# A change to a kernel

A Trainium2 kernel in Tile. Each change is traced through the code before it is run; then its result is given, and at the end why.

## The inputs

From the reference program:

~~~python
D_MODEL = 1024
BATCH = 1
SEQ = 1024
DEPTH = 1
POOL_GROUPS = 4
POOL_WINDOWS = (2, 4, 8, 16)
POOL_GROUP_W = 128
POOL_W = POOL_GROUPS * POOL_GROUP_W
POOL_OUT_GROUP_W = D_MODEL // POOL_GROUPS
ATTN_HEADS = 16
HEAD_DIM = 64
ATTN_W = ATTN_HEADS * HEAD_DIM
Q_BLOCK = 128
N_BRANCH = 2
IN_W = POOL_W + 3 * ATTN_W + ATTN_HEADS + N_BRANCH * D_MODEL
PEER_HEADS = 8
N_KEYS = 128
N_EXPERTS = N_KEYS * N_KEYS
PEER_HALF = 128
PEER_KEY_DIM = 2 * PEER_HALF
PEER_TOPK = 16
TOK_CHUNK = 128
N_MOD = 6
EPS = 1e-6
NEG_INF = -1e30
kernel_name = "hybrid_pool_fox_peer_adaln_block"
_drawn_inputs = setup_inputs
def setup_inputs(seed: int = 0) -> dict:
    key = jax.random.key(seed)
    ks = jax.random.split(key, 20)
    nrm = jax.random.normal
    d = D_MODEL
    x = nrm(ks[0], (BATCH, SEQ, d), jnp.float32)
    c = nrm(ks[1], (BATCH, d), jnp.float32)
    w_mod = nrm(ks[2], (DEPTH, d, N_MOD * d), jnp.float32) * (0.5 * d ** -0.5)
    b_mod = nrm(ks[3], (DEPTH, N_MOD * d), jnp.float32) * 0.02
    norm1_g = 1.0 + 0.02 * nrm(ks[4], (DEPTH, d), jnp.float32)
    w_in = nrm(ks[5], (DEPTH, d, IN_W), jnp.float32) * d ** -0.5
    b_f = jax.random.uniform(ks[6], (DEPTH, ATTN_HEADS), jnp.float32, 1.0, 4.0)
    w_pool = nrm(ks[7], (DEPTH, POOL_GROUPS, POOL_GROUP_W, POOL_OUT_GROUP_W), jnp.float32) * POOL_GROUP_W ** -0.5
    pool_scale = 1.0 + 0.02 * nrm(ks[8], (DEPTH, d), jnp.float32)
    w_out = nrm(ks[9], (DEPTH, d, d), jnp.float32) * d ** -0.5
    norm2_g = 1.0 + 0.02 * nrm(ks[10], (DEPTH, d), jnp.float32)
    peer_w_query = nrm(ks[11], (DEPTH, d, PEER_HEADS * PEER_KEY_DIM), jnp.float32) * d ** -0.5
    peer_sub_keys = nrm(ks[12], (DEPTH, PEER_HEADS, 2, N_KEYS, PEER_HALF), jnp.float32) * PEER_HALF ** -0.5
    peer_u = nrm(ks[13], (DEPTH, N_EXPERTS, d), jnp.float32) * d ** -0.5
    peer_v = nrm(ks[14], (DEPTH, N_EXPERTS, d), jnp.float32) * PEER_HEADS ** -0.5
    final_g = 1.0 + 0.02 * nrm(ks[15], (d,), jnp.float32)
    return {"x": x, "c": c, "w_mod": w_mod, "b_mod": b_mod, "norm1_g": norm1_g,
            "w_in": w_in, "b_f": b_f, "w_pool": w_pool, "pool_scale": pool_scale,
            "w_out": w_out, "norm2_g": norm2_g, "peer_w_query": peer_w_query,
            "peer_sub_keys": peer_sub_keys, "peer_u": peer_u, "peer_v": peer_v,
            "final_g": final_g}
def setup_inputs(seed=0):
    import zlib
    import numpy as np
    out = dict(_drawn_inputs(seed))
    spreads = {}
    factors = {'norm1_g': 5.014, 'pool_scale': 19.243, 'norm2_g': 31.448, 'final_g': 7.76}
    for name, (base, spread) in spreads.items():
        noise = np.random.default_rng([zlib.crc32(name.encode()), seed]).standard_normal(out[name].shape)
        drawn = base * np.exp(spread * noise) if base else spread * noise
        out[name] = __import__('jax').numpy.asarray(drawn.astype(out[name].dtype))
    for name, factor in factors.items():
        out[name] = (out[name] * factor).astype(out[name].dtype)
    return out
~~~

## The kernel

This version passes the check below. Parts that the changes do not touch are left out, as marked.

~~~python
from contextlib import ExitStack
import concourse.bass as bass
import concourse.tile as tile
from concourse import mybir
from concourse._compat import with_exitstack
F = mybir.dt.float32
R = mybir.dt.float32r
BF = mybir.dt.bfloat16
I32 = mybir.dt.int32
U32 = mybir.dt.uint32
AF = mybir.ActivationFunctionType
OP = mybir.AluOpType
AX = mybir.AxisListType
S = 1024
D = 1024
NCH = 8
HEADS = 16
PH = 8
TOPK = 16
WINDOWS = (2, 4, 8, 16)
EPS = 1e-6
NEG = -1e30
PHASES = ((0, 256), (256, 512), (768, 256))
DT0, DT1 = 1, 6
ND = (DT1 - DT0) * 128
NH = ND // 2
NC16 = ND // 16
GBUFS = 5
GSTEP = 1.46
CHW = 3.0
GC = 1.0
WX = (0, 0, 0)
RATES = (0.4, 1.2, 0.6)
WL = ((1, 4), (0, 1), (0, 1))
C_U, C_Q, C_K, C_V, C_F, C_GA, C_GB = 0, 4, 12, 20, 28, 29, 37
@with_exitstack
def block_kernel(ctx: ExitStack, tc: tile.TileContext, I, out, dbg=None):
    nc = tc.nc
    PS = bass.MemoryType.PSUM
    cst = ctx.enter_context(tc.tile_pool(name="cst", bufs=1))
    dram = ctx.enter_context(tc.tile_pool(name="dram", bufs=1, space=bass.MemoryType.DRAM))
    psum = ctx.enter_context(tc.tile_pool(name="psum", bufs=1, space=PS))
    sel = ctx.enter_context(tc.tile_pool(name="sel", bufs=1))
    gp = ctx.enter_context(tc.tile_pool(name="gp", bufs=1))
    W = {"i": 0, "m": 0}
    bg = {"todo": [], "credit": 0.0, "rate": 1.0}
    def tick(us):
        bg["credit"] += us * bg["rate"]
        while bg["todo"] and bg["credit"] > 0:
            cost = next(bg["todo"][0], None)
            if cost is None:
                bg["todo"].pop(0)
            else:
                bg["credit"] -= cost
        bg["credit"] = min(bg["credit"], 0.0)
    def drain(n=0):
        while len(bg["todo"]) > n:
            for _ in bg["todo"][0]:
                pass
            bg["todo"].pop(0)
    def z_tile(name="z"):
        return psum.tile([128, 512], F, name=name, tag="z", bufs=2)
    bank = {"n": 0, "free": True}
    def g_tile(name="G"):
        return psum.tile([128, 512], F, name=name, tag="G", bufs=1)
    def s_tile(name="s"):
        bank["n"] += 1
        if bank["free"] and bank["n"] % 3 == 0:
            return g_tile(name)
        return psum.tile([128, 512], F, name=name, tag="s", bufs=2)
    def pt_tile(name="pt"):
        return psum.tile([128, 512], F, name=name, tag="pt", bufs=2)
    def o_tile(name="o"):
        return psum.tile([128, 512], F, name=name, tag="o", bufs=1)
    ones = cst.tile([128, 128], F, name="ones")
    nc.vector.memset(ones, 1.0)
    ident = cst.tile([128, 128], F, name="ident")
    nc.gpsimd.affine_select(ident, ones, pattern=[[-1, 128]], compare_op=OP.is_equal, fill=0.0,
                            base=0, channel_multiplier=1)
    identb = cst.tile([128, 128], BF, name="identb")
# ... lines 81 to 84 left out
    maskb = cst.tile([128, 128], BF, name="maskb")
    nc.vector.tensor_copy(maskb, ones)
    iota = cst.tile([128, 128], F, name="iota")
    nc.gpsimd.iota(iota, pattern=[[1, 128]], base=0, channel_multiplier=0,
                   allow_small_or_imprecise_dtypes=True)
    epsc = cst.tile([128, 1], F, name="epsc")
    nc.vector.memset(epsc, EPS)
    corr = cst.tile([128, 4, 16], F, name="corr")
# ... lines 93 to 96 left out
    g1c = cst.tile([128, 8], F, name="g1c")
    g2c = cst.tile([128, 8], F, name="g2c")
    psc = cst.tile([128, 8], F, name="psc")
    bfc = cst.tile([16, 1], F, name="bfc")
    bm = cst.tile([128, 48], F, name="bm")
    modc = cst.tile([128, 48], F, name="modc")
    mts = cst.tile([48, 128], F, name="mts")
    uhist = cst.tile([128, 4, 16], F, name="uhist")
    nc.vector.memset(uhist, 0.0)
    flast = cst.tile([16, 1], F, name="flast")
# ... lines 107 to 109 left out
    modr = dram.tile([48, 128], F, name="modr")
    Fd = dram.tile([16, 2, S], F, name="Fd")
    kdh, kdl, vdh, vdl = {}, {}, {}, {}
    x1d = [dram.tile([128, D], F, name=f"x1d{t}") for t in range(8)]
    h2d = [dram.tile([128, D], F, name=f"h2d{t}") for t in range(8)]
    h2dT = [dram.tile([128, 8, ND], F, name=f"h2dT{x}") for x in range(2)]
    Gd = dram.tile([16, 128, NC16, 128], F, name="Gd")
    idx = {}
    gate = {}
    pairT = {}
    sh1, sc1, gt1, sh2, sc2, gt2 = (modc[:, 8 * i:8 * i + 8] for i in range(6))
    rs8 = cst.tile([128, 8], F, name="rs8")
    def mod_cols(mp, cb, lo, hi, bias=True):
        for i in range(lo, hi):
            wm = mp.tile([128, D], F, name="wm", tag="wm", bufs=4)
            d = nc.sync.dma_start(wm, I["w_mod"][i * 128:(i + 1) * 128, :])
            if lo >= 16:
                tc.keep_in_program_order(d)
            nc.vector.scalar_tensor_tensor(wm, wm, 1.0, cb, op0=OP.mult, op1=OP.mult,
                                           accum_out=modc[:, i:i + 1])
        if bias:
            nc.vector.tensor_add(modc[:, lo:hi], modc[:, lo:hi], bm[:, lo:hi])
    def mod_first(mp, cb):
        m2 = modc[:, 0:16].rearrange("p (a k) -> p k a", a=2)
        b2 = bm[:, 0:16].rearrange("p (a k) -> p k a", a=2)
        for k in range(8):
            mod_cols(mp, cb, k, k + 1, False)
            mod_cols(mp, cb, 8 + k, 9 + k, False)
            nc.vector.tensor_add(m2[:, k], m2[:, k], b2[:, k])
            nc.vector.scalar_tensor_tensor(sc1[:, k:k + 1], sc1[:, k:k + 1], 1.0, g1c[:, k:k + 1],
                                           op0=OP.add, op1=OP.mult)
    def rstd_rest(mp):
        ss = cst.tile([128, 6], F, name="ssr")
        for i in range(6):
            xt = mp.tile([128, D], F, name="wm", tag="wm", bufs=4)
            nc.sync.dma_start(xt, I["x"][(i + 2) * 128:(i + 3) * 128, :])
            nc.scalar.activation(xt, xt, AF.Square, accum_out=ss[:, i:i + 1])
            yield 1.0
        nc.scalar.activation(ss, ss, AF.Sqrt, scale=1.0 / D, bias=epsc)
        nc.vector.reciprocal(rs8[:, 2:8], ss)
    def mod_rest(mp, cb):
        nc.sync.dma_start(g2c, I["norm2_g"])
        for i in range(16, 48):
            yield 2.0
            mod_cols(mp, cb, i, i + 1)
        nc.vector.scalar_tensor_tensor(sc2, sc2, 1.0, g2c, op0=OP.add, op1=OP.mult)
    def mod_rows():
        mt = pt_tile("mt")
        nc.tensor.transpose(mt[:48, :128], modc, ident)
        nc.scalar.activation(mts, mt[:48, :128], AF.Copy)
        nc.sync.dma_start(modr, mts)
    def mod_row(i):
        return modr[8 * i:8 * i + 8, :].rearrange("a b -> (a b)").partition_broadcast(128)
    def rms(src, kind):
        ss = cst.tile([128, 4], F, name="ss", tag="ss" + kind, bufs=2)
        for h in range(2):
            junk = s_tile("junk")
            nc.scalar.activation(junk, src[:, h * 512:h * 512 + 512], AF.Square, accum_out=ss[:, h:h + 1])
        nc.vector.tensor_add(ss[:, 2:3], ss[:, 0:1], ss[:, 1:2])
        nc.scalar.activation(ss[:, 3:4], ss[:, 2:3], AF.Sqrt, scale=1.0 / D, bias=epsc)
        nc.vector.reciprocal(ss[:, 3:4], ss[:, 3:4])
        return ss[:, 3:4]
    def mv(dst, src):
        fix = lambda a: a.bitcast(F) if a.dtype == R else a
        nc.sync.dma_start(fix(dst), fix(src))
    def split(hi, lo, src, eng_lo):
        nc.scalar.activation(hi, src, AF.Copy)
        eng_lo.tensor_tensor(lo, src, hi.bitcast(F), op=OP.subtract)
    wcount = [0, (1, 1)]
    def wl_eng():
        wcount[0] += 1
        on_dve, per = wcount[1]
        return nc.vector if wcount[0] % per < on_dve else nc.gpsimd
    def load_w(src, eng=None):
        wr = W["p"].tile([128, 8, 128], F, name="wr", tag="wr", bufs=2)
        nc.sync.dma_start(wr, src)
        W["i"] = (W["i"] + 1) % (W["n"] + W["m"])
        wp, n = (W["p"], W["n"]) if W["i"] < W["n"] else (W["x"], W["m"])
        wh = wp.tile([128, 8, 128], R, name="wh", tag="wh", bufs=n)
        wl = wp.tile([128, 8, 128], R, name="wl", tag="wl", bufs=n)
        split(wh, wl, wr, eng or wl_eng())
        return wh, wl
    def w_row(name):
        return W["p"].tile([128, 8, 128], F, name=name, tag="wr", bufs=2).rearrange("p a b -> p (a b)")
    def mm3(ps, ah, al, bh, bl, start, stop):
        nc.tensor.matmul(ps, ah, bh, start=start, stop=False)
        nc.tensor.matmul(ps, ah, bl, start=False, stop=False)
        nc.tensor.matmul(ps, al, bh, start=False, stop=stop)
    class Ph:
        pass
    def tpool(name, side):
        return tc.alloc_tile_pool(name=name, bufs=1, side=side, reuse_waits="tile")
    def head(p):
        c = Ph()
        c.p = p
        c.t0, c.n = PHASES[p]
        c.NQ, c.qb0 = c.n // 128, c.t0 // 128
        c.KL = c.t0 + c.n
        c.near = "right" if p % 2 == 0 else "left"
        c.far = "left" if p % 2 == 0 else "right"
        c.big = tpool(f"big{p}", c.near)
        c.pooled, c.res = {}, {}
        n = c.n
        def tile_(tag, bufs=1, dt=F, w=None):
            if tag == "full" and w is None:
                return tile_(tag, bufs, dt, n + 16)[:, :n]
            return c.big.tile([128, w or n], dt, name=tag, tag=tag, bufs=bufs)
        def p_tile(name):
            return c.big.tile([128, D], F, name=name, tag="P", bufs=4)
        c.tile, c.p_tile = tile_, p_tile
        c.xs = []
        for i in range(c.NQ):
            xt = p_tile("xt")
            nc.sync.dma_start(xt, I["x"][c.t0 + i * 128:c.t0 + (i + 1) * 128, :])
            rs = rs8[:, c.qb0 + i:c.qb0 + i + 1] if p else rms(xt, "a")
            nc.vector.tensor_scalar(xt, xt, rs, None, op0=OP.mult)
            c.xs.append(xt)
        return c
    def to_T(c, tiles, sc, sh, th, tl, src):
        wh, wl = load_w(src)
        z = z_tile()[:, :c.n]
        def mm(k):
            mm3(z, wh[:, k], wl[:, k], th[:, k], tl[:, k], k == 0, k == 7)
        for k in range(8):
# ... lines 234 to 236 left out
            full = c.tile("full", 3)
# ... lines 238 to 244 left out
    def head2(c):
        n, t0 = c.n, c.t0
        c.hTh = c.big.tile([128, 8, n], R, name="hTh", tag="A")
        c.hTl = c.big.tile([128, 8, n], R, name="hTl", tag="B")
        z = to_T(c, c.xs, sc1, sh1, c.hTh, c.hTl, I["w_in"][C_F])
        zf, e1 = (c.tile("full", 3)[:16] for _ in range(2))
        nc.scalar.activation(zf, z[:16], AF.Identity, bias=bfc)
        nc.scalar.activation(e1, zf, AF.Abs)
        nc.scalar.activation(e1, e1, AF.Exp, scale=-1.0)
        nc.scalar.activation(e1, e1, AF.Ln, bias=1.0)
        nc.vector.scalar_tensor_tensor(e1, zf, 0.0, e1, op0=OP.min, op1=OP.subtract)
        nc.vector.tensor_tensor_scan(zf, e1, e1, flast, op0=OP.add, op1=OP.bypass)
        nc.vector.tensor_copy(flast, zf[:, n - 1:n])
        nc.vector.tensor_scalar(e1, zf, -1.0, None, op0=OP.mult)
        fhl = c.big.tile([48, n], R, name="fhl", tag="fhl", bufs=1)
        fh, fl = fhl[0:16], fhl[32:48]
        split(fh, fl, e1, nc.vector)
        mv(Fd[:, 0, t0:t0 + n], fh)
        mv(Fd[:, 1, t0:t0 + n], fl)
        if dbg and "F" in dbg:
            nc.sync.dma_start(dbg["F"][:, t0:t0 + n], zf)
    def proj(c, src, xh, xl):
        wh, wl = load_w(src)
        z = z_tile()[:, :c.n]
        for k in range(8):
            mm3(z, wh[:, k], wl[:, k], xh[:, k], xl[:, k], k == 0, k == 7)
        tick(24 * c.n * 0.00043)
        return z
    def u_unit(c, j):
        g, n = j // 2, c.n
        if j % 2:
            return
        w = WINDOWS[g]
        z = proj(c, I["w_in"][C_U + g], c.hTh, c.hTl)
        u = c.p_tile("u")[:, :n + 16]
        nc.vector.tensor_copy(u[:, :16], uhist[:, g, :])
        nc.scalar.activation(u[:, 16:], z, AF.Copy)
        nc.vector.tensor_copy(uhist[:, g, :], u[:, n:n + 16])
        cur, step = u, 1
        while step < w:
            nx = c.tile("full", 3, w=n + 16)
            b0 = 2 * step - 1
            nc.vector.tensor_add(nx[:, b0:], cur[:, b0:], cur[:, b0 - step:n + 16 - step])
            cur, step = nx, step * 2
        if c.p == 0:
            nc.vector.tensor_mul(cur[:, 16:32], cur[:, 16:32], corr[:, g, :])
        pl = c.tile("full", 3)
        nc.vector.scalar_tensor_tensor(pl, cur[:, 16:], 1.0 / w, u[:, 16:], op0=OP.mult, op1=OP.subtract)
        ph = c.tile("plh", 1, R)
        plo = c.tile("pll", 1, R)
        split(ph, plo, pl, nc.vector)
        wr = w_row("wpr")[:, :256]
        nc.sync.dma_start(wr, I["w_pool"][g])
        wh = c.big.tile([128, 256], R, name="wph", tag="wph", bufs=1)
        wl = c.big.tile([128, 256], R, name="wpl", tag="wpl", bufs=1)
        split(wh, wl, wr, nc.gpsimd)
        c.pooled[g] = (ph, plo, wh, wl)
    def g_unit(c, j):
        n = c.n
        z = proj(c, I["w_in"][C_GA + j], c.hTh, c.hTl)
        sA = c.tile("sA", 1)
        nc.scalar.activation(sA, z, AF.Sigmoid)
        z2 = proj(c, I["w_in"][C_GB + j], c.hTh, c.hTl)
        sB = c.tile("sB", 1)
        nc.scalar.activation(sB, z2, AF.Sigmoid)
        ph, plo, wh, wl = c.pooled[j // 2]
        E = slice((j % 2) * 128, (j % 2) * 128 + 128)
        z3 = z_tile()[:, :n]
        mm3(z3, wh[:, E], wl[:, E], ph, plo, True, True)
        nc.vector.scalar_tensor_tensor(sA, z3, psc[:, j:j + 1], sA, op0=OP.mult, op1=OP.mult)
        c.res[j] = (sA, sB)
    def phase(c, nxt):
        p, t0, n, NQ, qb0, KL, big = c.p, c.t0, c.n, c.NQ, c.qb0, c.KL, c.big
        wcount[1] = WL[p]
        hTh, hTl = c.hTh, c.hTl
# ... lines 320 to 323 left out
        def m_tile(tag, bufs=1, dt=F):
            return kq.tile([128, n], dt, name=tag, tag=tag, bufs=bufs)
        KS1, KS2, QS1, QS2 = {}, {}, {}, {}
        for a in range(2):
            lo = slice(64, 128) if a == 0 else slice(0, 64)
            KS1[a] = kq.tile([128, KL], R, name=f"ks1_{a}")
            KS2[a] = kq.tile([128, KL], R, name=f"ks2_{a}")
            nc.gpsimd.memset(KS2[a][lo].bitcast(F), 0.0)
            for s in range(2):
                QS1[s, a] = kq.tile([128, n], R, name=f"qs1_{s}{a}")
                QS2[s, a] = kq.tile([128, n], R, name=f"qs2_{s}{a}")
                nc.gpsimd.memset(QS2[s, a][lo].bitcast(F), 1.0)
        VH = kq.tile([128, KL // 128, 128], R, name="vh")
        VL = kq.tile([128, KL // 128, 128], R, name="vl")
        yd = [[dram.tile([128, n], F, name=f"yd{p}_{j}_{x}") for x in range(2)] for j in range(8)]
        def q_unit(j):
            s = j % 2
            z = proj(c, I["w_in"][C_Q + j], hTh, hTl)
            for a in range(2):
                H = slice(a * 64, a * 64 + 64)
                L = slice(64 - a * 64, 128 - a * 64)
                nc.scalar.activation(QS1[s, a][H], z[H], AF.Copy, scale=0.125)
                nc.scalar.activation(QS2[s, a][H], z[H], AF.Copy, scale=0.125)
                nc.vector.scalar_tensor_tensor(QS1[s, a][L], z[H], 0.125, QS1[s, a][H].bitcast(F),
                                               op0=OP.mult, op1=OP.subtract)
        def k_unit(j):
            z = proj(c, I["w_in"][C_K + j], hTh, hTl)
            T = slice(t0, t0 + n)
            for a in range(2):
                H = slice(a * 64, a * 64 + 64)
                L = slice(64 - a * 64, 128 - a * 64)
# ... lines 355 to 359 left out
                if not last:
                    kh = dram.tile([64, n], F, name=f"kdh{p}_{j}{a}")
                    kl = dram.tile([64, n], F, name=f"kdl{p}_{j}{a}")
# ... lines 363 to 365 left out
                for pp, (pt0, pn) in enumerate(PHASES[:p]):
                    TT = slice(pt0, pt0 + pn)
# ... lines 368 to 370 left out
        def v_unit(j):
            z = proj(c, I["w_in"][C_V + j], hTh, hTl)
            vt = c.tile("full", 3)
            nc.scalar.activation(vt, z, AF.Copy)
            pv = pt_tile()[:, :n]
            for i in range(NQ):
                nc.tensor.transpose(pv[:, i * 128:(i + 1) * 128], vt[:, i * 128:(i + 1) * 128], ident)
            B = slice(qb0, qb0 + NQ)
            pv3 = pv.rearrange("p (k e) -> p k e", k=NQ)
            split(VH[:, B], VL[:, B], pv3, nc.vector)
            if not last:
                vh = dram.tile([128, NQ, 128], F, name=f"vdh{p}_{j}")
                vl = dram.tile([128, NQ, 128], F, name=f"vdl{p}_{j}")
                vdh[p, j], vdl[p, j] = vh, vl
                mv(vh, VH[:, B])
                mv(vl, VL[:, B])
            for pp, (pt0, pn) in enumerate(PHASES[:p]):
                BB = slice(pt0 // 128, (pt0 + pn) // 128)
                mv(VH[:, BB], vdh[pp, j])
                mv(VL[:, BB], vdl[pp, j])
        def att_units(j):
            s = j % 2
            num = m_tile("num", 1)
            rb = m_tile("den", 1)
            dn = mi.tile([128, NQ, 2, 2], F, name="dn", tag="dn", bufs=2)
            units = []
            def s_part(a, q, Pt):
                i = qb0 + q
                Lk = (i + 1) * 128
                Q = slice(q * 128, q * 128 + 128)
                parts = [(c, min(c + 512, Lk)) for c in range(0, Lk, 512)]
                mx = mi.tile([128, 2], F, name="mx", tag="mx", bufs=4)
                tiles = []
                for x, (c0, c1) in enumerate(parts):
                    sp = s_tile()
                    w = c1 - c0
                    dg = c1 == Lk
                    nc.tensor.matmul(sp[:, :w], QS1[s, a][:, Q], KS1[a][:, c0:c1], start=True, stop=False)
                    nc.tensor.matmul(sp[:, :w], QS2[s, a][:, Q], KS2[a][:, c0:c1], start=False, stop=not dg)
                    if dg:
                        nc.tensor.matmul(sp[:, w - 128:w], identb, maskb, start=False, stop=True)
                    nc.vector.tensor_reduce(mx[:, x:x + 1], sp[:, :w], axis=AX.X, op=OP.max, negate=True)
                    tiles.append(sp)
                if len(parts) == 2:
                    nc.vector.tensor_tensor(mx[:, 0:1], mx[:, 0:1], mx[:, 1:2], op=OP.min)
                for x, ((c0, c1), sp) in enumerate(zip(parts, tiles)):
                    nc.scalar.activation(Pt[:, c0:c1], sp[:, :c1 - c0], AF.Exp, bias=mx[:, 0:1],
                                         accum_out=dn[:, q, a, x:x + 1])
                if len(parts) == 2:
                    nc.vector.tensor_add(dn[:, q, a, 0:1], dn[:, q, a, 0:1], dn[:, q, a, 1:2])
            def r_unit(pi):
                Qs = slice(2 * pi, 2 * pi + 2)
                rr = dn[:, Qs, :, 1]
                nc.vector.reciprocal(rr, dn[:, Qs, :, 0])
                re = mi.tile([128, 2, 2, 64], F, name="re", tag="re", bufs=1)
                nc.scalar.activation(re, rr[:, :, :, None].to_broadcast([128, 2, 2, 64]), AF.Copy)
                pr = pt_tile()
                for b in range(2):
                    nc.tensor.matmul(pr[:, b * 128:b * 128 + 128], re[:, b].rearrange("p a e -> p (a e)"), ident,
                                     start=True, stop=True)
                nc.scalar.activation(rb[:, pi * 256:pi * 256 + 256], pr[:, :256], AF.Copy)
            def s_unit(a, pi, Ps):
                for b in range(2):
                    Pt = p_tile("P")
                    s_part(a, 2 * pi + b, Pt)
                    Ps.append(Pt)
                    tick(0.11 * (qb0 + 2 * pi + b + 1))
            def o_unit(a, pi, Ps):
                i1 = qb0 + 2 * pi + 1
                H = slice(a * 64, a * 64 + 64)
                o = o_tile()
                for kg in range(0, i1 + 1, 2):
                    pt = pt_tile()
                    lastg = kg + 1 == i1
                    for c in range(2):
                        kb = kg + c
                        K = slice(kb * 128, kb * 128 + 128)
# ... lines 448 to 453 left out
                    th = mi.tile([128, 512], R, name="th", tag="th", bufs=2)
                    tl = mi.tile([128, 512], R, name="tl", tag="tl", bufs=2)
                    split(th[:, :w], tl[:, :w], pt[:, :w], nc.vector)
                    for c in range(2):
                        kb = kg + c
                        w0 = 128 if kb == i1 else 256
                        T = slice(c * 256, c * 256 + w0)
                        mm3(o[:, 256 - w0:256], VH[:, kb], VL[:, kb], th[:, T], tl[:, T], kb == 0, kb == i1)
                tick(0.55 * (i1 + 1))
                C = slice(pi * 256, pi * 256 + 256)
# ... lines 464 to 478 left out
            PS_ = {}
            def su(a, pi):
                PS_[a, pi] = []
                units.append(lambda: s_unit(a, pi, PS_[a, pi]))
            def ou(a, pi):
                units.append(lambda: o_unit(a, pi, PS_[a, pi]))
# ... lines 485 to 498 left out
        for j in range(8):
# ... lines 500 to 508 left out
            if j == 7:
                c.yh = big.tile([128, 8, n], R, name="yTh", tag="A")
                c.yl = big.tile([128, 8, n], R, name="yTl", tag="B")
                for jj in range(7):
                    mv(c.yh[:, jj], yd[jj][0])
                    mv(c.yl[:, jj], yd[jj][1])
            fin()
            if j < 7:
                k_unit(j + 1)
                v_unit(j + 1)
        W["m"] = 0
        kq.release()
        nc_ = nxt()
        if nc_:
            head2(nc_)
        x1 = []
        for i in range(NQ):
            xt = p_tile("x1")
            nc.sync.dma_start(xt, I["x"][t0 + i * 128:t0 + (i + 1) * 128, :])
            x1.append(xt)
        for e in range(8):
            z = proj(c, I["w_out"][e], c.yh, c.yl)
            ev = c.tile("full", 3)
            nc.scalar.activation(ev, z, AF.Copy, scale=gt1[:, e:e + 1])
            pt = pt_tile()
            for i in range(NQ):
                nc.tensor.transpose(pt[:, i * 128:(i + 1) * 128], ev[:, i * 128:(i + 1) * 128], ident)
            for i in range(NQ):
                E = slice(e * 128, e * 128 + 128)
                nc.vector.tensor_tensor(x1[i][:, E], x1[i][:, E], pt[:, i * 128:(i + 1) * 128], op=OP.add)
        if nc_:
            u_unit(nc_, 0)
            g_unit(nc_, 0)
        for i in range(NQ):
            tt = qb0 + i
            nc.sync.dma_start(x1d[tt], x1[i])
# ... lines 545 to 548 left out
        h2h = big.tile([128, 8, n], R, name="h2h", tag="A")
        h2l = big.tile([128, 8, n], R, name="h2l", tag="B")
# ... lines 551 to 553 left out
        if dl:
            T = slice(dl[0] * 128, dl[-1] * 128 + 128)
            o = (qb0 + dl[0] - DT0) * 128
            mv(h2dT[0][:, :, o:o + len(dl) * 128], h2h[:, :, T])
            mv(h2dT[1][:, :, o:o + len(dl) * 128], h2l[:, :, T])
        if gl:
            s2r, sh2r = w_row("s2r"), w_row("sh2r")
# ... lines 561 to 566 left out
        sp_ = sel if p == 2 else sel1
        tv = [sp_.tile([128, PH, 2, 16], F, name="mv", tag="mv", bufs=2 if p == 2 else 4) for _ in range(NQ)]
        tx = [sp_.tile([128, PH, 2, 16], U32, name="mxi", tag="mxi", bufs=2 if p == 2 else 4) for _ in range(NQ)]
        for ch in range(16):
            h, half = ch // 2, ch % 2
            z = proj(c, I["w_query"][ch], h2h, h2l) if ch else z0
            q2 = c.tile("full", 3)
            nc.scalar.activation(q2, z, AF.Copy)
            ky = big.tile([128, 128], F, name="ky", tag="ky", bufs=2)
            nc.sync.dma_start(ky, I["keys"][ch])
            ps = pt_tile()[:, :n]
            for i in range(NQ):
                nc.tensor.matmul(ps[:, i * 128:(i + 1) * 128], q2[:, i * 128:(i + 1) * 128], ky,
                                 start=True, stop=True)
            sc = big.tile([128, n], F, name="sc", tag="sc", bufs=1)
            nc.scalar.activation(sc, ps, AF.Copy)
            for i in range(NQ):
                s_ = sc[:, i * 128:(i + 1) * 128]
                m_, x_ = tv[i][:, h, half], tx[i][:, h, half]
                tmp = sel.tile([128, 128], F, name="tmp", tag="tmp", bufs=2)
# ... lines 587 to 593 left out
    def choose(tt, mv_, mx_):
        yield 0.0
        dense = DT0 <= tt < DT1
        buf = sel.tile([128, 1024], F, name="cand", tag="cand", bufs=1)
        cand = buf[:, :PH * 96].rearrange("p (h x) -> p h x", h=PH)
        oh = buf.rearrange("p (h k x) -> p h k x", h=PH, k=16)
        pk = sel.tile([128, 896], F, name="pk", tag="pk", bufs=1)
        a1, b1 = mv_[:, :, 0, :], mv_[:, :, 1, :]
        for o, r0, r1, w in ((0, 0, 2, 16), (32, 2, 4, 8), (48, 4, 16, 4)):
# ... lines 603 to 607 left out
        ts = sel.tile([128, PH, 16], F, name="ts", tag="ts", bufs=1)
        ti = sel.tile([128, PH, 16], U32, name="ti", tag="ti", bufs=1)
        for h in range(PH):
            tmp = sel.tile([128, 128], F, name="tmp", tag="tmp", bufs=2)[:, :96]
# ... lines 612 to 619 left out
        ra, rb, w0, w1, pf = (pk[:, i * 128:i * 128 + 128] for i in range(5))
        u0 = sel.tile([128, 128], U32, name="u0", tag="u0", bufs=1)
# ... lines 622 to 649 left out
        gt = sel.tile([128, PH, 16], F, name="gate", tag="gated" if dense else f"gate{tt}", bufs=1)
        nc.vector.tensor_tensor(gt, ts, ts[:, :, 0:1].to_broadcast([128, PH, 16]), op=OP.subtract)
        nc.scalar.activation(gt, gt, AF.Exp)
        dn = sel.tile([128, PH], F, name="dn", tag="dn", bufs=1)
        nc.vector.tensor_reduce(dn, gt, axis=AX.X, op=OP.add)
        nc.vector.reciprocal(dn, dn)
        nc.vector.tensor_tensor(gt, gt, dn[:, :, None].to_broadcast([128, PH, 16]), op=OP.mult)
        gf = gt.rearrange("p h k -> p (h k)")
        if not dense or (dbg and "idx" in dbg):
            ix = sel.tile([128, 128], I32, name=f"idx{tt}")
            nc.vector.scalar_tensor_tensor(ix, w0, 128.0, w1, op0=OP.mult, op1=OP.add)
            idx[tt] = ix
            gate[tt] = gf
        yield CHW
        if dense:
            tr = sel1.tile([128, 3, 128], F, name="pairT", tag="pairT", bufs=DT1 - DT0)
            pt = pt_tile()
            for x, src in enumerate((w0, w1, gf)):
                nc.tensor.transpose(pt[:, x * 128:(x + 1) * 128], src, ident)
            nc.scalar.activation(tr, pt[:, :384].rearrange("p (a b) -> p a b", a=3), AF.Copy)
            pairT[tt] = tr
        if dbg and "idx" in dbg:
            nc.sync.dma_start(dbg["idx"][tt * 128:(tt + 1) * 128], ix)
            nc.sync.dma_start(dbg["gate"][tt * 128:(tt + 1) * 128], gate[tt])
    def gather(table, col):
        g = gp.tile([128, D], F, name="g", tag="g", bufs=GBUFS)
        d = nc.gpsimd.indirect_dma_start(out=g, out_offset=None, in_=table,
                                         in_offset=bass.IndirectOffsetOnAxis(ap=col, axis=0))
        tc.keep_in_program_order(d)
        return g
    def experts(tt):
        h2 = gp.tile([128, D], F, name="h2", tag="ha", bufs=1)
        nc.sync.dma_start(h2, h2d[tt])
        dots = gp.tile([128, 128], F, name="dots", tag="dots", bufs=1)
        for k in range(128):
            yield GSTEP
            g = gather(I["peer_u"], idx[tt][:, k:k + 1])
            nc.vector.scalar_tensor_tensor(g, g, 1.0, h2, op0=OP.mult, op1=OP.mult, accum_out=dots[:, k:k + 1])
        nc.scalar.activation(dots, dots, AF.Gelu)
        nc.vector.tensor_mul(dots, dots, gate[tt])
        acc = gp.tile([128, D], F, name="acc", tag="ha", bufs=1)
        for k in range(128):
            yield GSTEP
            g = gather(I["peer_v"], idx[tt][:, k:k + 1])
            if k == 0:
                nc.vector.tensor_scalar(acc, g, dots[:, 0:1], None, op0=OP.mult)
            else:
                nc.vector.scalar_tensor_tensor(acc, g, dots[:, k:k + 1], acc, op0=OP.mult, op1=OP.add)
        yield GSTEP
        r0 = gp.tile([128, D], F, name="r0", tag="g", bufs=GBUFS)
        nc.sync.dma_start(r0, mod_row(5))
        nc.vector.tensor_tensor(acc, acc, r0, op=OP.mult)
        finish(tt, acc, lambda nm: gp.tile([128, D], F, name=nm, tag="g", bufs=GBUFS), "g")
    def finish(tt, acc, row, kind):
        r1, r2 = row("r1"), row("r2")
        nc.sync.dma_start(r1, x1d[tt])
        nc.sync.dma_start(r2, I["final_g"].partition_broadcast(128))
        nc.vector.tensor_tensor(acc, acc, r1, op=OP.add)
        rs = rms(acc, kind)
        nc.vector.scalar_tensor_tensor(acc, acc, rs, r2, op0=OP.mult, op1=OP.mult)
        nc.sync.dma_start(out[tt * 128:(tt + 1) * 128, :], acc)
    def gates(gb, tt):
        Gb = {}
        tr = pairT[tt]
        dg = gb.tile([128, 2, 128], F, name="dg", tag="dg", bufs=1)
        du = gb.tile([128, 128], I32, name="du", tag="du", bufs=1)
        nc.vector.tensor_copy(du, tr[:, 1])
        nc.vector.tensor_scalar(du, du, 4, None, op0=OP.logical_shift_right)
        nc.vector.tensor_copy(dg[:, 0], du)
        nc.vector.scalar_tensor_tensor(dg[:, 1], dg[:, 0], -16.0, tr[:, 1], op0=OP.mult, op1=OP.add)
        def digits(c):
            T = slice(c * 16, c * 16 + 16)
            hi = gb.tile([128, 16, 8], F, name="hi", tag="hi", bufs=2)
            lo = gb.tile([128, 16, 16], F, name="lo", tag="lo", bufs=2)
            for o, d, n in ((hi, 0, 8), (lo, 1, 16)):
                nc.vector.tensor_tensor(o, iota[:, None, :n].to_broadcast([128, 16, n]),
                                        dg[:, d, T][:, :, None].to_broadcast([128, 16, n]), op=OP.is_equal)
            nc.gpsimd.tensor_tensor(hi, hi, tr[:, 2, T][:, :, None].to_broadcast([128, 16, 8]), op=OP.mult)
            return hi, lo
        def prep(q):
            if q % 4 == 0:
                Gb["d"] = digits(q // 4)
            hi, lo = Gb["d"]
            T = slice(q * 4, q * 4 + 4)
            X = slice(q % 4 * 4, q % 4 * 4 + 4)
            o1 = gb.tile([128, 4, 128], F, name="o1", tag="o1", bufs=3)
            o2 = gb.tile([128, 4, 8, 16], F, name="o2", tag="o2", bufs=3)
            nc.gpsimd.tensor_tensor(o2, hi[:, X, :, None].to_broadcast([128, 4, 8, 16]),
                                    lo[:, X, None, :].to_broadcast([128, 4, 8, 16]), op=OP.mult)
            nc.vector.tensor_tensor(o1, iota[:, None, :].to_broadcast([128, 4, 128]),
                                    tr[:, 0, T][:, :, None].to_broadcast([128, 4, 128]), op=OP.is_equal)
            return o1, o2.rearrange("p t a b -> p t (a b)")
        def use(q, o1, o2):
            c, r = divmod(q, 4)
            if r == 0:
                Gb[0] = gb.tile([128, 16, 8, 16], F, name="Gb", tag="Gb", bufs=2)
            ps = g_tile()
            for b in range(4):
                nc.tensor.matmul(ps[:, b * 128:(b + 1) * 128], o1[:, b], o2[:, b], start=True, stop=True)
            nc.scalar.activation(Gb[0][:, :, :, 4 * r:4 * r + 4].rearrange("p g i t -> p t (g i)"),
                                 ps.rearrange("p (t i) -> p t i", t=4), AF.Copy)
            if r == 3:
                nc.sync.dma_start(Gd[:, :, (tt - DT0) * 8 + c, :].rearrange("g p x -> p g x"),
                                  Gb[0].rearrange("p g i t -> p g (i t)"))
        last = None
        for q in range(32):
            yield GC
            cur = prep(q)
            if last:
                yield 0.1
                use(q - 1, *last)
            last = cur
        use(31, *last)
    def dense_experts():
        wcount[1] = (0, 1)
        dd = tpool("dd", "left")
        h2h = dd.tile([128, 8, ND], R, name="h2h")
        h2l = dd.tile([128, 8, ND], R, name="h2l")
        for k in range(8):
            mv(h2h[:, k], h2dT[0][:, k])
            mv(h2l[:, k], h2dT[1][:, k])
        acc = dd.tile([128, 8, ND], F, name="accT")
        A = {}
        def up(e):
            if e % 8 == 0:
                Gg = dd.tile([128, NC16, 8, 16], F, name="Gg", tag="Gg", bufs=1)
                nc.sync.dma_start(Gg, Gd[e // 8].rearrange("p c (i t) -> p c i t", i=8))
                A["G"] = Gg
            wh, wl = load_w(I["ut"][e])
            G = A["G"][:, :, e % 8, :]
            A[e] = []
            for h in range(2):
                z = (z_tile() if h == 0 else pt_tile())[:, :NH]
                T = slice(h * NH, h * NH + NH)
                for k in range(8):
                    mm3(z, wh[:, k], wl[:, k], h2h[:, k, T], h2l[:, k, T], k == 0, k == 7)
                ge = dd.tile([128, NH], F, name="ge", tag="ge", bufs=3)
                ah = dd.tile([128, NH], R, name="ah", tag="ah", bufs=16)
                al = dd.tile([128, NH], R, name="al", tag="al", bufs=16)
                nc.scalar.activation(ge, z, AF.Gelu)
                ge3 = ge.rearrange("p (c t) -> p c t", t=16)
                nc.vector.tensor_tensor(ge3, ge3, G[:, h * NC16 // 2:(h + 1) * NC16 // 2], op=OP.mult)
                split(ah, al, ge, nc.vector)
                A[e].append((ah, al))
                tick(12 * ND * 0.00043)
        def down(gr, c):
            wh, wl = load_w(I["vt"][gr * 8 + c], nc.vector if c % 4 else nc.gpsimd)
            for h in range(2):
                o = s_tile("oT")[:, :NH]
                T = slice(h * NH, h * NH + NH)
# ... lines 800 to 812 left out
        for c in range(8):
            nc.scalar.activation(acc[:, c], acc[:, c], AF.Copy, scale=gt2[:, c:c + 1])
        for i in range(DT1 - DT0):
            yt = A["G"].rearrange("p a b c -> p (a b c)")[:, (i % 4) * D:(i % 4) * D + D]
            for hf in range(2):
                pt = pt_tile()
                for c in range(4):
                    nc.tensor.transpose(pt[:, c * 128:(c + 1) * 128],
                                        acc[:, hf * 4 + c, i * 128:(i + 1) * 128], ident)
                nc.scalar.activation(yt[:, hf * 512:hf * 512 + 512], pt, AF.Copy)
            finish(DT0 + i, yt, w_row, "d")
        dd.release()
    W["p"], W["n"] = tpool("wp", "right"), 2
    sel1 = tpool("sel1", "left")
    mp = tpool("mod", "left")
    cb = mp.tile([128, D], F, name="cb")
    nc.sync.dma_start(cb, I["c"].partition_broadcast(128))
    c = head(0)
    mod_first(mp, cb)
    nc.sync.dma_start(bfc, I["b_f"])
    nc.sync.dma_start(psc, I["pool_scale"])
    head2(c)
    u_unit(c, 0)
    g_unit(c, 0)
    bg["todo"] += [rstd_rest(mp), mod_rest(mp, cb)]
    def next_head(p):
        def f():
            if p == 1:
                drain()
                mod_rows()
                mp.release()
            return head(p)
        return f
    c, ch = phase(c, next_head(1))
    bg["todo"] += ch + [experts(tt) for tt in range(DT0)]
    bg["rate"] = RATES[0]
    c, ch = phase(c, next_head(2))
    gb = tpool("gb", "left")
    bank["free"] = False
    rest_ = bg["todo"]
    bg["todo"] = [gates(gb, t) for t in range(DT0, 2)]
    for i, g in enumerate(ch):
        bg["todo"] += [g] + ([gates(gb, 2 + i)] if 2 + i < DT1 else [])
    bg["rate"] = RATES[1]
    c, ch = phase(c, lambda: None)
    drain()
    gb.release()
    bank["free"] = True
    sel1.release()
    W["p"].release()
    W["p"], W["n"] = tpool("wd", "right"), 3
    bg["todo"] = ch + rest_ + [experts(tt) for tt in range(DT1, 8)]
    bg["rate"] = RATES[2]
    dense_experts()
    drain()
    W["p"].release()
_OUT = (1, 1024, 1024)
def _layout(inputs):
    import numpy as np
    g = {k: np.asarray(v) for k, v in inputs.items()}
    def col(a):
        return np.ascontiguousarray(a.reshape(-1, 128).T)
    def chunks(w):
        return np.ascontiguousarray(w.reshape(8, 128, -1, 128).transpose(2, 1, 0, 3))
    w = g["w_in"][0]
    o_f = 512 + 3 * 1024
    w_in = np.concatenate([chunks(w[:, :o_f]), chunks(w[:, o_f:o_f + 128]), chunks(w[:, o_f + 16:])])
    return {
        "x": np.ascontiguousarray(g["x"][0]),
        "c": np.ascontiguousarray(g["c"][0]),
        "w_mod": np.ascontiguousarray(g["w_mod"][0].T),
        "b_mod": col(g["b_mod"][0]),
        "norm1_g": col(g["norm1_g"][0]),
        "norm2_g": col(g["norm2_g"][0]),
        "pool_scale": col(g["pool_scale"][0]),
        "b_f": np.ascontiguousarray(g["b_f"][0].reshape(16, 1)),
        "w_in": w_in,
        "w_pool": np.ascontiguousarray(g["w_pool"][0]),
        "w_out": chunks(g["w_out"][0]),
        "w_query": chunks(g["peer_w_query"][0]),
        "keys": np.ascontiguousarray(g["peer_sub_keys"][0].transpose(0, 1, 3, 2).reshape(16, 128, 128)),
        "peer_u": np.ascontiguousarray(g["peer_u"][0]),
        "ut": np.ascontiguousarray(g["peer_u"][0].reshape(128, 128, 8, 128).transpose(1, 3, 2, 0)),
        "vt": np.ascontiguousarray(g["peer_v"][0].reshape(128, 16, 8, 8, 128).transpose(1, 3, 0, 2, 4)).reshape(128, 128, 8, 128),
        "peer_v": np.ascontiguousarray(g["peer_v"][0]),
        "final_g": np.ascontiguousarray(g["final_g"]),
    }
def kernel(**inputs):
    import concourse.bacc as _bacc
    import concourse.tile as _tile
    from concourse.bass_utils import run_bass_kernel_spmd as _run
    nc = _bacc.Bacc("TRN2", target_bir_lowering=False, num_devices=1)
    lay = _layout(inputs)
    I = {n: nc.dram_tensor(n, a.shape, mybir.dt.from_np(a.dtype), kind="ExternalInput").ap() for n, a in lay.items()}
    out = nc.dram_tensor("out_0", [S, D], F, kind="ExternalOutput").ap()
    with _tile.TileContext(nc, schedule_with_timeline_sim=True) as tc:
        block_kernel(tc, I, out)
    r = _run(nc, [lay], core_ids=[0])
    return r.results[0]["out_0"].reshape(_OUT)
~~~

## The check

Each version is built for the chip and then run in the instruction-level simulator with its race detector on. The run must end, and the outputs must be finite and agree with the reference within bounds. A version can fail by a data race, a semaphore race, a deadlock, NaN or inf, wrong values, a read of memory that it has not written, or a refusal by the build. The simulator fills memory that was never written with NaN and refuses most reads of bytes that still belong to an earlier tile. Tile gives a tile its slot at its first write; tiles of one tag take their slots in the order in which the code first writes them, while other ready work may be reordered; a deadlock over slots is found when the kernel is built.

## Change 1, to the kernel above

~~~diff
--- before.py
+++ after.py
@@ -20,17 +20,20 @@
 WINDOWS = (2, 4, 8, 16)
 EPS = 1e-6
 NEG = -1e30
-PHASES = ((0, 256), (256, 512), (768, 256))
+PHASES = ((0, 512), (512, 256), (768, 256))
 DT0, DT1 = 1, 6
 ND = (DT1 - DT0) * 128
 NH = ND // 2
 NC16 = ND // 16
-GBUFS = 5
+GBUFS = 3
+GMORE = 2
 GSTEP = 1.46
 CHW = 3.0
 GC = 1.0
+WO = 0
+HP = 500
 WX = (0, 0, 0)
-RATES = (0.4, 1.2, 0.6)
+RATES = (0.7, 0.8, 0.65)
 WL = ((1, 4), (0, 1), (0, 1))
 C_U, C_Q, C_K, C_V, C_F, C_GA, C_GB = 0, 4, 12, 20, 28, 29, 37
 @with_exitstack
@@ -119,9 +122,9 @@
     pairT = {}
     sh1, sc1, gt1, sh2, sc2, gt2 = (modc[:, 8 * i:8 * i + 8] for i in range(6))
     rs8 = cst.tile([128, 8], F, name="rs8")
-    def mod_cols(mp, cb, lo, hi, bias=True):
+    def mod_cols(cb, lo, hi, bias=True):
         for i in range(lo, hi):
-            wm = mp.tile([128, D], F, name="wm", tag="wm", bufs=4)
+            wm = gp.tile([128, D], F, name="wm", tag="g", bufs=GBUFS)
             d = nc.sync.dma_start(wm, I["w_mod"][i * 128:(i + 1) * 128, :])
             if lo >= 16:
                 tc.keep_in_program_order(d)
@@ -129,29 +132,30 @@
                                            accum_out=modc[:, i:i + 1])
         if bias:
             nc.vector.tensor_add(modc[:, lo:hi], modc[:, lo:hi], bm[:, lo:hi])
-    def mod_first(mp, cb):
+    def mod_first(cb):
         m2 = modc[:, 0:16].rearrange("p (a k) -> p k a", a=2)
         b2 = bm[:, 0:16].rearrange("p (a k) -> p k a", a=2)
         for k in range(8):
-            mod_cols(mp, cb, k, k + 1, False)
-            mod_cols(mp, cb, 8 + k, 9 + k, False)
+            mod_cols(cb, k, k + 1, False)
+            mod_cols(cb, 8 + k, 9 + k, False)
             nc.vector.tensor_add(m2[:, k], m2[:, k], b2[:, k])
             nc.vector.scalar_tensor_tensor(sc1[:, k:k + 1], sc1[:, k:k + 1], 1.0, g1c[:, k:k + 1],
                                            op0=OP.add, op1=OP.mult)
-    def rstd_rest(mp):
-        ss = cst.tile([128, 6], F, name="ssr")
-        for i in range(6):
-            xt = mp.tile([128, D], F, name="wm", tag="wm", bufs=4)
-            nc.sync.dma_start(xt, I["x"][(i + 2) * 128:(i + 3) * 128, :])
-            nc.scalar.activation(xt, xt, AF.Square, accum_out=ss[:, i:i + 1])
+    def rstd_rest():
+        t1 = PHASES[1][0] // 128
+        ss = cst.tile([128, 8 - t1], F, name="ssr")
+        for i in range(t1, 8):
+            xt = gp.tile([128, D], F, name="wm", tag="g", bufs=GBUFS)
+            nc.sync.dma_start(xt, I["x"][i * 128:(i + 1) * 128, :])
+            nc.scalar.activation(xt, xt, AF.Square, accum_out=ss[:, i - t1:i - t1 + 1])
             yield 1.0
         nc.scalar.activation(ss, ss, AF.Sqrt, scale=1.0 / D, bias=epsc)
-        nc.vector.reciprocal(rs8[:, 2:8], ss)
-    def mod_rest(mp, cb):
+        nc.vector.reciprocal(rs8[:, t1:8], ss)
+    def mod_rest(cb):
         nc.sync.dma_start(g2c, I["norm2_g"])
         for i in range(16, 48):
             yield 2.0
-            mod_cols(mp, cb, i, i + 1)
+            mod_cols(cb, i, i + 1)
         nc.vector.scalar_tensor_tensor(sc2, sc2, 1.0, g2c, op0=OP.add, op1=OP.mult)
     def mod_rows():
         mt = pt_tile("mt")
@@ -302,10 +306,10 @@
     def g_unit(c, j):
         n = c.n
         z = proj(c, I["w_in"][C_GA + j], c.hTh, c.hTl)
-        sA = c.tile("sA", 1)
+        sA = c.tile("sA", 2)
         nc.scalar.activation(sA, z, AF.Sigmoid)
         z2 = proj(c, I["w_in"][C_GB + j], c.hTh, c.hTl)
-        sB = c.tile("sB", 1)
+        sB = c.tile("sB", 2)
         nc.scalar.activation(sB, z2, AF.Sigmoid)
         ph, plo, wh, wl = c.pooled[j // 2]
         E = slice((j % 2) * 128, (j % 2) * 128 + 128)
@@ -390,8 +394,8 @@
                 mv(VL[:, BB], vdl[pp, j])
         def att_units(j):
             s = j % 2
-            num = m_tile("num", 1)
-            rb = m_tile("den", 1)
+            num = m_tile("num", 2)
+            rb = m_tile("den", 2)
             dn = mi.tile([128, NQ, 2, 2], F, name="dn", tag="dn", bufs=2)
             units = []
             def s_part(a, q, Pt):
@@ -518,15 +522,21 @@
                 v_unit(j + 1)
         W["m"] = 0
         kq.release()
+        if p == 2:
+            hx = W["hx"] = tpool("hx", "left")
+            W["h2"] = [hx.tile([128, 8, ND], R, name="h2x") for _ in range(2)]
+            for k in range(8):
+                for x in range(2):
+                    mv(W["h2"][x][:, k], h2dT[x][:, k])
         nc_ = nxt()
-        if nc_:
-            head2(nc_)
         x1 = []
         for i in range(NQ):
             xt = p_tile("x1")
             nc.sync.dma_start(xt, I["x"][t0 + i * 128:t0 + (i + 1) * 128, :])
             x1.append(xt)
         for e in range(8):
+            if nc_ and e == WO:
+                head2(nc_)
             z = proj(c, I["w_out"][e], c.yh, c.yl)
             ev = c.tile("full", 3)
             nc.scalar.activation(ev, z, AF.Copy, scale=gt1[:, e:e + 1])
@@ -564,9 +574,8 @@
                 nc.gpsimd.tensor_tensor(x1[i], x1[i], s2r, op=OP.mult)
                 nc.gpsimd.tensor_tensor(x1[i], x1[i], sh2r, op=OP.add)
                 nc.sync.dma_start(h2d[qb0 + i], x1[i])
-        sp_ = sel if p == 2 else sel1
-        tv = [sp_.tile([128, PH, 2, 16], F, name="mv", tag="mv", bufs=2 if p == 2 else 4) for _ in range(NQ)]
-        tx = [sp_.tile([128, PH, 2, 16], U32, name="mxi", tag="mxi", bufs=2 if p == 2 else 4) for _ in range(NQ)]
+        tv = [sel.tile([128, PH, 2, 16], F, name="mv", tag="mv", bufs=4) for _ in range(NQ)]
+        tx = [sel.tile([128, PH, 2, 16], U32, name="mxi", tag="mxi", bufs=4) for _ in range(NQ)]
         for ch in range(16):
             h, half = ch // 2, ch % 2
             z = proj(c, I["w_query"][ch], h2h, h2l) if ch else z0
@@ -662,7 +671,7 @@
             gate[tt] = gf
         yield CHW
         if dense:
-            tr = sel1.tile([128, 3, 128], F, name="pairT", tag="pairT", bufs=DT1 - DT0)
+            tr = W["gb"].tile([128, 3, 128], F, name="pairT", tag="pairT", bufs=DT1 - DT0)
             pt = pt_tile()
             for x, src in enumerate((w0, w1, gf)):
                 nc.tensor.transpose(pt[:, x * 128:(x + 1) * 128], src, ident)
@@ -671,8 +680,14 @@
         if dbg and "idx" in dbg:
             nc.sync.dma_start(dbg["idx"][tt * 128:(tt + 1) * 128], ix)
             nc.sync.dma_start(dbg["gate"][tt * 128:(tt + 1) * 128], gate[tt])
+    X = {"i": 0, "p": None}
+    def g_row(name):
+        X["i"] = (X["i"] + 1) % (GBUFS + (GMORE if X["p"] else 0))
+        if X["i"] < GBUFS:
+            return gp.tile([128, D], F, name=name, tag="g", bufs=GBUFS)
+        return X["p"].tile([128, D], F, name=name, tag="g", bufs=GMORE)
     def gather(table, col):
-        g = gp.tile([128, D], F, name="g", tag="g", bufs=GBUFS)
+        g = g_row("g")
         d = nc.gpsimd.indirect_dma_start(out=g, out_offset=None, in_=table,
                                          in_offset=bass.IndirectOffsetOnAxis(ap=col, axis=0))
         tc.keep_in_program_order(d)
@@ -696,10 +711,10 @@
             else:
                 nc.vector.scalar_tensor_tensor(acc, g, dots[:, k:k + 1], acc, op0=OP.mult, op1=OP.add)
         yield GSTEP
-        r0 = gp.tile([128, D], F, name="r0", tag="g", bufs=GBUFS)
+        r0 = g_row("r0")
         nc.sync.dma_start(r0, mod_row(5))
         nc.vector.tensor_tensor(acc, acc, r0, op=OP.mult)
-        finish(tt, acc, lambda nm: gp.tile([128, D], F, name=nm, tag="g", bufs=GBUFS), "g")
+        finish(tt, acc, g_row, "g")
     def finish(tt, acc, row, kind):
         r1, r2 = row("r1"), row("r2")
         nc.sync.dma_start(r1, x1d[tt])
@@ -761,20 +776,17 @@
             last = cur
         use(31, *last)
     def dense_experts():
+        h2h, h2l = W["h2"]
         wcount[1] = (0, 1)
-        dd = tpool("dd", "left")
-        h2h = dd.tile([128, 8, ND], R, name="h2h")
-        h2l = dd.tile([128, 8, ND], R, name="h2l")
-        for k in range(8):
-            mv(h2h[:, k], h2dT[0][:, k])
-            mv(h2l[:, k], h2dT[1][:, k])
+        dd = tpool("dd", "right")
+        W["x"], W["m"] = dd, 1
+        X["p"] = dd
         acc = dd.tile([128, 8, ND], F, name="accT")
         A = {}
         def up(e):
             if e % 8 == 0:
-                Gg = dd.tile([128, NC16, 8, 16], F, name="Gg", tag="Gg", bufs=1)
-                nc.sync.dma_start(Gg, Gd[e // 8].rearrange("p c (i t) -> p c i t", i=8))
-                A["G"] = Gg
+                A["G"] = dd.tile([128, NC16, 8, 16], F, name="Gg", tag="Gg", bufs=1)
+                nc.sync.dma_start(A["G"], Gd[e // 8].rearrange("p c (i t) -> p c i t", i=8))
             wh, wl = load_w(I["ut"][e])
             G = A["G"][:, :, e % 8, :]
             A[e] = []
@@ -821,50 +833,46 @@
                                         acc[:, hf * 4 + c, i * 128:(i + 1) * 128], ident)
                 nc.scalar.activation(yt[:, hf * 512:hf * 512 + 512], pt, AF.Copy)
             finish(DT0 + i, yt, w_row, "d")
+        W["m"], X["p"] = 0, None
+        drain()
         dd.release()
     W["p"], W["n"] = tpool("wp", "right"), 2
-    sel1 = tpool("sel1", "left")
-    mp = tpool("mod", "left")
-    cb = mp.tile([128, D], F, name="cb")
+    cb = gp.tile([128, D], F, name="cb", tag="ha", bufs=1)
     nc.sync.dma_start(cb, I["c"].partition_broadcast(128))
     c = head(0)
-    mod_first(mp, cb)
+    mod_first(cb)
     nc.sync.dma_start(bfc, I["b_f"])
     nc.sync.dma_start(psc, I["pool_scale"])
     head2(c)
     u_unit(c, 0)
     g_unit(c, 0)
-    bg["todo"] += [rstd_rest(mp), mod_rest(mp, cb)]
+    bg["todo"] += [rstd_rest(), mod_rest(cb)]
     def next_head(p):
         def f():
             if p == 1:
                 drain()
                 mod_rows()
-                mp.release()
             return head(p)
         return f
     c, ch = phase(c, next_head(1))
-    bg["todo"] += ch + [experts(tt) for tt in range(DT0)]
+    gb = W["gb"] = tpool("gb", "right")
+    bank["free"] = False
+    late = [experts(tt) for tt in range(DT0)]
+    bg["todo"] = ch[:DT0] + [f for i in range(DT0, 4) for f in (ch[i], gates(gb, i))]
     bg["rate"] = RATES[0]
     c, ch = phase(c, next_head(2))
-    gb = tpool("gb", "left")
-    bank["free"] = False
-    rest_ = bg["todo"]
-    bg["todo"] = [gates(gb, t) for t in range(DT0, 2)]
-    for i, g in enumerate(ch):
-        bg["todo"] += [g] + ([gates(gb, 2 + i)] if 2 + i < DT1 else [])
+    bg["todo"] += [f for i in range(4, DT1) for f in (ch[i - 4], gates(gb, i))] + late
     bg["rate"] = RATES[1]
     c, ch = phase(c, lambda: None)
+    rest_ = late if late[0] in bg["todo"] else []
+    bg["todo"] = [f for f in bg["todo"] if f not in late]
     drain()
     gb.release()
     bank["free"] = True
-    sel1.release()
-    W["p"].release()
-    W["p"], W["n"] = tpool("wd", "right"), 3
     bg["todo"] = ch + rest_ + [experts(tt) for tt in range(DT1, 8)]
     bg["rate"] = RATES[2]
     dense_experts()
-    drain()
+    W["hx"].release()
     W["p"].release()
 _OUT = (1, 1024, 1024)
 def _layout(inputs):
~~~

### Trace

1. Hunks in diff order.
- `PHASES` becomes (0,512), (512,256), (768,256). `GBUFS` 3, `GMORE` 2, `WO` 0, `HP` 500 (no printed use), `RATES` new.
- `mod_cols`, `mod_first`, `rstd_rest`, `mod_rest`: staging moves from pool `mod`, tag `wm`, to `gp`, tag `g`. `rstd_rest` starts at tile `t1`.
- `g_unit`: `sA`, `sB` get 2 bufs. `att_units`: `num`, `den` get 2 bufs.
- `phase`: at p == 2 after `kq.release()` a left pool `hx` with two `h2x` tiles, filled from `h2dT`. `head2(nc_)` moves into the `e` loop at `e == WO`.
- `tv`, `tx`: always `sel`, bufs 4.
- `choose`: `pairT` moves to `W["gb"]`.
- `g_row`: rows from `gp`, and from `X["p"]` when set.
- `dense_experts`: `h2h, h2l = W["h2"]`; `dd` goes right; `W["x"]`, `W["m"]` = dd, 1; drain before `dd.release()`.
- Main: `sel1`, `mod` and `wd` go; `cb` in `gp` tag `ha`; `gb` right after phase 0; `late` reorders the experts.

2. Phase indices. Phase 0 has NQ 4, qb0 0, KL 512; phase 1 NQ 2, qb0 4, KL 768; phase 2 NQ 2, qb0 6, KL 1024. `z_tile()[:, :c.n]` with n = 512 fills one bank of 512 fp32. In `mv(h2dT[0][:, :, o:...])`, tiles 1..3 give o = 0, width 384; tiles 4, 5 give o = (4+0-1)*128 = 384, width 256; the end is 640 = ND. `dl` itself is left out, but with DT0 = 1 and DT1 = 6 these are the dense tiles. In `s_part`, phase 1 has Lk 640 or 768, so two parts; `mx` and `dn` have two columns. Closed.

3. Does `rs8` get written before `head(1)` reads it? t1 = 512 // 128 = 4; `ss` is [128,4]; i = 4..7 write columns 0..3, and `rs8[:, 4:8]` is written. `head(1)` reads columns 4, 5 and `head(2)` 6, 7. `drain()` in `next_head(1)` precedes `head(p)`, so the reciprocal is traced first. Phase 0 uses `rms` instead.

4. `cb` in tag `ha`, bufs 1. Readers are `mod_first` and `mod_rest`, all traced by that same `drain()`. The next `ha` tile is `h2` in `experts`, which joins `bg["todo"]` only after phase 1. The `wm` tiles are written and read within one trip, so 3 slots of `g` rotate. No cycle arises.

5. `head2(nc_)` at e = 0: the `x1` tiles come from phase c's own `big`, whereas `head2` works in `nc_`'s. `z_tile` has two slots, and `to_T`'s z is read into `zf` before the following `proj`. `u_unit(nc_, 0)` still follows the loop. Nothing reads `nc_.hTh` before `head2`.

6. `tv` with 4 slots of `mv`: phase 0 takes 4, phase 1 two more, phase 2 two more. Phase 1 needs `choose(0)` and `choose(1)` traced before its score section. They are first in the list, with only `gates(gb, 1)` to follow: 32 trips at about 1.1 = 35. Before its scores phase 1 ticks over roughly 50 `proj` at 24*256*0.00043 = 2.64, about 130, times 0.7 = 92, plus attention. Two chooses cost a few `CHW` each, so they finish well earlier. Phase 2 needs chooses 2 and 3, which are next in line. This holds.

7. Pool stacks. Right: wp, big0 (gone by the end of phase 0), gb, kq1 (released), big2, then gb released, then dd over wp. The base releases wp from the right after phase 2, so big2 is gone by then. Left, among the pools from `tpool`: kq0 (released), big1, then kq2 over nothing else once big1 is released, then hx. Lines 320 to 323, which create kq and mi, are left out. On the printed lines the order is last in, first out: `dd.release()`, `W["hx"].release()`, `W["p"].release()`.

8. `pairT` in `W["gb"]`: `gb` is assigned before any phase 0 choose resumes; 5 slots serve 5 tiles; `gb.release()` comes after `drain()`. `late` leaves the list before that drain and returns through `rest_` only if unfinished. Sound.

9. `g_row`: `X["i"]` runs modulo 5 while dd is set; 0..2 go to `gp`, 3 and 4 to dd. Each row is consumed in the same trip as its gather, with no yield between, so none survives in dd when `X["p"]` becomes None. `load_w` has i in 0..2, with 2 using dd bufs 1; `wh`, `wl` are consumed in `up` directly, and `down` is partly left out.

10. The `hx` tiles:
`hx = W["hx"] = tpool("hx", "left")`
`W["h2"] = [hx.tile([128, 8, ND], R, name="h2x") for _ in range(2)]`
`tpool` allocates with `bufs=1`. No `tag` and no `bufs` are passed, and both calls carry the same name. Are these two slots or one? Untagged tiles take their name as tag, tiles produced in a loop share it, and one tag shares `bufs` slots. So both land on tag `h2x` with one slot. The other untagged names confirm that a distinct name is what separates tiles: `f"ks1_{a}"`, `f"qs1_{s}{a}"`, `f"yd{p}_{j}_{x}"`, `f"h2dT{x}"`; and the removed lines used "h2h" and "h2l". Wherever this kernel wants several tiles of one name live, it passes a tag with bufs.

11. Run the fill. k = 0, x = 0: `mv(W["h2"][0][:, 0], h2dT[0][:, 0])` is tile 0's first write and takes the slot. k = 0, x = 1: tile 1's first write needs a slot of `h2x`, which frees only when every accessor of tile 0 is done. Those accessors include the writes for k = 1..7 and all the reads in `up`:
`mm3(z, wh[:, k], wl[:, k], h2h[:, k, T], h2l[:, k, T], k == 0, k == 7)`
`mm3` accumulates in one bank: `matmul(ps, ah, bh)`, then `matmul(ps, ah, bl)`, then `matmul(ps, al, bh)`. bh is tile 0 and bl is tile 1. The second matmul needs tile 1 written; tile 1 needs tile 0 released; tile 0's release needs the third matmul, which sits behind the second on the TensorE queue, and the reads of every later k and e up to 127. That is a cycle. Reordering other ready work cannot break it, since both tiles must be live together. The slot wait is found while the kernel is built.

12. Could another failure come earlier? Space: the phase totals include left-out pools and cannot be formed; phase 0 now has n = 512 with KL 512 where the passing phase 1 had KL 768, and the mod pool is gone. The source of `h2dT` is fully written by phase 1's end, before phase 2's reads, with DRAM tile dependencies tracked. No printed line gives a refusal.

13. Weighing. The one fault is certain on every schedule if the untagged name is the tag: two simultaneously live `h2x` tiles over a single slot. The remaining doubt is only whether the builder separates repeated untagged names, and the sharing rule says it does not. The forecast is a deadlock over slots, reported at build.

Verdict before the run: it deadlocks (chance of passing: 7 in 100).

### Result

The version deadlocked.

~~~text
DeadlockException: Deadlock detected!
Tile h2x_16279 (needed by I-16281, InstDMACopy from kernel.py::178) is waiting for a slot of tag 'h2x' (without tag= or offset=, a tile's tag is its name) of pool 'hx' (bufs=1); all of that tag's slots are held by h2x_16278.
Tile Gg_19031 (needed by I-19032, InstDMACopy from kernel.py::789) is waiting for a slot of tag 'Gg' (without tag= or offset=, a tile's tag is its name) of pool 'dd' (bufs=1); all of that tag's slots are held by Gg_17699.
Tile z_17890 (needed by I-17891, InstMatmult from kernel.py::199) is waiting for a slot of tag 'z' (without tag= or offset=, a tile's tag is its name) of pool 'psum' (bufs=2); all of that tag's slots are held by z_17707, z_17796.
Tile pt_17934 (needed by I-17935, InstMatmult from kernel.py::199) is waiting for a slot of tag 'pt' (without tag= or offset=, a tile's tag is its name) of pool 'psum' (bufs=2); all of that tag's slots are held by pt_17744, pt_17840.
Tile wr_18159 (needed by I-18160, InstDMACopy from kernel.py::189) is waiting for a slot of tag 'wr' (without tag= or offset=, a tile's tag is its name) of pool 'wp' (bufs=2); all of that tag's slots are held by wr_17991, wr_18075.
Tile wh_17993 (needed by I-17995, InstActivation from kernel.py::180) is waiting for a slot of tag 'wh' (without tag= or offset=, a tile's tag is its name) of pool 'dd' (bufs=1); all of that tag's slots are held by wh_17703.
Tile wh_18077 (needed by I-18079, InstActivation from kernel.py::180) is waiting for a slot of tag 'wh' (without tag= or offset=, a tile's tag is its name) of pool 'wp' (bufs=2); all of that tag's slots are held by wh_17792, wh_17886.
Tile h2_24348 (needed by I-24349, InstDMACopy from kernel.py::697) is waiting for a slot of tag 'ha' of pool 'gp' (bufs=1); all of that tag's slots are held by acc_20891.
[cut]
~~~

## Trying a fix

Steps 10 and 11 found this fault. The message's tile h2x_16279 waits for a slot of tag 'h2x' in pool 'hx' (bufs=1), held by h2x_16278; the waits for Gg, z, pt, wr, wh and h2 printed before the cut follow from it. Two distinct names supply two slots.

~~~diff
--- before.py
+++ after.py
@@ -525,5 +525,5 @@
         if p == 2:
             hx = W["hx"] = tpool("hx", "left")
-            W["h2"] = [hx.tile([128, 8, ND], R, name="h2x") for _ in range(2)]
+            W["h2"] = [hx.tile([128, 8, ND], R, name=f"h2x{x}") for x in range(2)]
             for k in range(8):
                 for x in range(2):
~~~

Tags h2x0 and h2x1 hold one slot each, so both halves can be live while mm3 reads them. The pool hx grows to 2 * 8 * 640 * 4 = 40960 bytes per partition, as much as the two tiles took in dd before. The remaining risk is space, with dd, wp and hx live at once, or a second fault behind the first, such as the order of the pools on the right. The message showed dd's tiles already being asked for, so the repair more likely passes than not. Chance of passing: 82 in 100.

The patched version passed the check.

The run confirms that separate tags end the build's deadlock, that the pools fit and that no second fault stood behind it; the patched version was not run on a chip. The patch cures the fault and keeps the whole change, giving up no overlap. An explicit `tag=` per tile, or `bufs=2` on this line, would be another mend at the same place. The run does not test the change's other hunks one by one.

## Why change 1 failed

The deciding rule is printed in the message: "without tag= or offset=, a tile's tag is its name". Tiles of one tag share that tag's slots, and a pool from `tpool` gives each tag one slot unless the tile passes `bufs`, so two tiles that are read together need two tags or a tag with two slots. In the passing kernel the tiles were named "h2h" and "h2l" in `dd`, and each had its own slot.

On a chip. The build stops while the instructions are being ordered, so no program exists and nothing reaches a chip.

The trace in hindsight. The forecast was right. Steps 10 and 11 decided it: the shared name, then the run of the fill up to the second tile's first write.

One side statement is false. Step 6 says that only `gates(gb, 1)` follows the first two chooses; the list also holds `ch[2]`, `gates(gb, 2)`, `ch[3]` and `gates(gb, 3)`. Step 7's "kq2 over nothing else once big1 is released" rests on left-out lines and is a guess.

The result settles the doubt in step 13 about repeated untagged names. The patched version's pass shows that the pools fit and that their order of allocation and release is accepted. Step 6's tick estimate is not printed by any run.

To carry over. When a change builds several tiles in a loop or comprehension, check that tiles live together have distinct tags, or that their shared tag has a slot for each; without `tag=` or `offset=`, the name is the tag.
